# A change to a kernel

A Trainium2 kernel in Tile for eight cores. Each change is traced through the code before it is run; then its result is given, and at the end why.

## The inputs

From the reference program:

~~~python
D_MODEL = 2048
BATCH = 1
SEQ = 512
DEPTH = 2
N_META = 16
N_MIXERS = 2
EPS = 1e-6
A_INNER = 2 * D_MODEL
A_HEADS = 8
A_HEAD_IN = A_INNER // A_HEADS
A_DV = A_HEAD_IN
A_DQK = A_HEAD_IN // 2
A_CONV = 4
A_CHUNK = 64
B_HEAD_DIM = 128
B_HEADS = D_MODEL // B_HEAD_DIM
B_INNER = B_HEADS * B_HEAD_DIM
B_QBLOCK = 128
N_A = (DEPTH + 1) // 2
N_B = DEPTH // 2
kernel_name = 'hybrid_mlstm_fox_meta'
_drawn_inputs = setup_float32
def setup_float32(seed: int = 0) -> dict:
    key = jax.random.key(0)
    ks = jax.random.split(key, 24)
    nrm = jax.random.normal
    f32 = jnp.float32
    x = nrm(ks[0], (BATCH, SEQ, D_MODEL), f32)
    meta_tokens = nrm(ks[1], (N_META, D_MODEL), f32)
    a_norm = 1.0 + 0.02 * nrm(ks[2], (N_A, D_MODEL), f32)
    a_w_in = nrm(ks[3], (N_A, D_MODEL, 3 * A_INNER), f32) * D_MODEL ** -0.5
    a_conv_w = nrm(ks[4], (N_A, A_CONV, A_INNER), f32) * A_CONV ** -0.5
    a_conv_b = 0.02 * nrm(ks[5], (N_A, A_INNER), f32)
    a_w_q = nrm(ks[6], (N_A, A_HEADS, A_HEAD_IN, A_DQK), f32) * A_HEAD_IN ** -0.5
    a_w_k = nrm(ks[7], (N_A, A_HEADS, A_HEAD_IN, A_DQK), f32) * A_HEAD_IN ** -0.5
    a_w_v = nrm(ks[8], (N_A, A_HEADS, A_HEAD_IN, A_DV), f32) * A_HEAD_IN ** -0.5
    gate_in = 2 * A_HEADS * A_DQK + A_HEADS * A_DV
    a_w_gate = nrm(ks[9], (N_A, gate_in, 2 * A_HEADS), f32) * gate_in ** -0.5
    b_in = 0.1 * nrm(ks[10], (N_A, A_HEADS), f32)
    b_fg = jnp.linspace(3.0, 6.0, A_HEADS, dtype=f32)[None, :] + 0.1 * nrm(ks[11], (N_A, A_HEADS), f32)
    a_b_gate = jnp.concatenate([b_in, b_fg], axis=-1)
    a_head_norm = 1.0 + 0.02 * nrm(ks[12], (N_A, A_INNER), f32)
    a_skip = 1.0 + 0.02 * nrm(ks[13], (N_A, A_INNER), f32)
    a_w_out = nrm(ks[14], (N_A, A_INNER, D_MODEL), f32) * A_INNER ** -0.5
    b_norm = 1.0 + 0.02 * nrm(ks[15], (N_B, D_MODEL), f32)
    b_w_in = nrm(ks[16], (N_B, D_MODEL, 4 * B_INNER + B_HEADS), f32) * D_MODEL ** -0.5
    b_b_f = 3.0 + 0.5 * nrm(ks[17], (N_B, B_HEADS), f32)
    b_q_norm = 1.0 + 0.02 * nrm(ks[18], (N_B, B_HEAD_DIM), f32)
    b_k_norm = 1.0 + 0.02 * nrm(ks[19], (N_B, B_HEAD_DIM), f32)
    b_w_out = nrm(ks[20], (N_B, B_INNER, D_MODEL), f32) * B_INNER ** -0.5
    final_norm = 1.0 + 0.02 * nrm(ks[21], (D_MODEL,), f32)
    return {'x': x, 'meta_tokens': meta_tokens,
            'a_norm': a_norm, 'a_w_in': a_w_in, 'a_conv_w': a_conv_w, 'a_conv_b': a_conv_b,
            'a_w_q': a_w_q, 'a_w_k': a_w_k, 'a_w_v': a_w_v, 'a_w_gate': a_w_gate, 'a_b_gate': a_b_gate,
            'a_head_norm': a_head_norm, 'a_skip': a_skip, 'a_w_out': a_w_out,
            'b_norm': b_norm, 'b_w_in': b_w_in, 'b_b_f': b_b_f, 'b_q_norm': b_q_norm,
            'b_k_norm': b_k_norm, 'b_w_out': b_w_out, 'final_norm': final_norm}
def setup_float32(seed=0):
    import zlib
    import numpy as np
    out = dict(_drawn_inputs(seed))
    spreads = {}
    factors = {'a_conv_b': 3.274,
     'a_head_norm': 5.773,
     'a_skip': 8.0,
     'b_norm': 8.0,
     'b_q_norm': 8.0,
     'b_k_norm': 8.0,
     'final_norm': 2.764}
    for name, (base, spread) in spreads.items():
        noise = np.random.default_rng([zlib.crc32(name.encode()), seed]).standard_normal(out[name].shape)
        drawn = base * np.exp(spread * noise) if base else spread * noise
        out[name] = __import__('jax').numpy.asarray(drawn.astype(out[name].dtype))
    for name, factor in factors.items():
        out[name] = (out[name] * factor).astype(out[name].dtype)
    return out
def setup_inputs():
    return {k: jnp.asarray(v).astype(jnp.bfloat16) for k, v in setup_float32(0).items()}
~~~

## The kernel

This version passes the check below. Parts that the changes do not touch are left out, as marked.

~~~python
import math
from concourse import bass, mybir
F32 = mybir.dt.float32
BF = mybir.dt.bfloat16
FH = mybir.dt.float16
ACT = mybir.ActivationFunctionType
ALU = mybir.AluOpType
GROUPS = [list(range(8))]
CORES = ("core_a", "core_b", "hbm")
N_META = 16
EPS = 1e-6
BIG = 1e30
T0 = [0, 272]
NT = [272, 256]
SG = [[(0, 128), (128, 128), (256, 16)], [(0, 128), (128, 128)]]
NP = [384, 256]
def input_shard_spec():
    return {
        "a_norm": (None, CORES),
        "a_conv_w": (None, None, CORES),
        "a_conv_b": (None, CORES),
        "a_w_q": (None, CORES, None, None),
        "a_w_k": (None, CORES, None, None),
        "a_w_v": (None, CORES, None, None),
        "a_head_norm": (None, CORES),
        "a_skip": (None, CORES),
        "a_w_out": (None, None, CORES),
        "b_norm": (None, CORES),
        "b_w_out": (None, None, CORES),
        "final_norm": (CORES,),
        "b_b_f": (None, CORES),
    }
def kernel(tc, ins, outs):
    nc = tc.nc
    pid = nc.sync.partition_id()
    x = ins["x"]
    meta = ins["meta_tokens"]
    out = outs[0]
    with (
        tc.sbuf_pool(name="cst", bufs=1) as cp,
        tc.sbuf_pool(name="wgt", bufs=1) as wp,
        tc.sbuf_pool(name="act", bufs=1) as ap,
        tc.sbuf_pool(name="tmp", bufs=2) as tp,
        tc.psum_pool(name="pmm", bufs=4) as pmm,
        tc.psum_pool(name="ptr", bufs=2) as ptr,
        tc.psum_pool(name="psc", bufs=2) as psc,
    ):
        V, S, G, PE, SP = nc.vector, nc.scalar, nc.gpsimd, nc.tensor, nc.sync
        def t272():
            return tp.tile([128, 272], F32, name="s272", bufs=4)
        def t2():
            return tp.tile([128, 2, 272], F32, name="t2", bufs=3)
        def mm_bank():
            return pmm.tile([128, 512], F32, name="mm")
        def sm_bank():
            return ptr.tile([128, 512], F32, name="tr")
        S.preload_act_table_set("natural_log_exp_and_others")
        xs = wp.tile([128, 5, 256], BF, name="xs")
        cs = bass.ds(pid * 256, 256)
        S.dma_start(out=xs[0:16, 0, :], in_=meta[:, bass.ds(S.partition_id() * 256, 256)])
        SP.dma_start(out=xs[16:128, 0, :], in_=x[0, 0:112, cs])
        SP.dma_start(out=xs[:, 1, :], in_=x[0, 112:240, cs])
        SP.dma_start(out=xs[0:16, 2, :], in_=x[0, 240:256, cs])
        SP.dma_start(out=xs[:, 3:5, :], in_=x[0, 256:512, cs].rearrange("(g p) f -> p g f", p=128))
        id_f = cp.tile([128, 128], F32, name="id_f")
        G.memset(id_f[:], 1.0)
        G.affine_select(out=id_f[:], in_=id_f[:], compare_op=ALU.is_equal, fill=0.0, base=0, pattern=[[-1, 128]], channel_multiplier=1)
        id_b = cp.tile([128, 128], BF, name="id_b")
        V.tensor_copy(id_b[:], id_f[:])
        small = cp.tile([128, 64], BF, name="small")
        smallf = cp.tile([128, 64], F32, name="smallf")
# ... lines 72 to 76 left out
        b_f = smallf[:, 48:50]
        g_a = smallf[:, 50:52]
        qkw = cp.tile([128, 1], F32, name="qkw")
        def load_cols(q, dst, src):
            q.dma_start(out=dst, in_=src.rearrange("(n p) -> p n", p=128), allow_slow_non_contiguous=True)
        load_cols(S, small[:, 50:52], ins["a_norm"][0, :])
        V.tensor_copy(g_a, small[:, 50:52])
        def load_small():
            for j in range(4):
                load_cols(G, small[:, 16 + 4 * j:20 + 4 * j], ins["a_conv_w"][0, j, :])
            load_cols(G, small[:, 32:36], ins["a_conv_b"][0, :])
            load_cols(G, small[:, 36:40], ins["a_head_norm"][0, :])
            load_cols(G, small[:, 40:44], ins["a_skip"][0, :])
            load_cols(G, small[:, 44:46], ins["b_norm"][0, :])
            load_cols(G, small[:, 46:47], ins["b_q_norm"][0, :])
            load_cols(G, small[:, 47:48], ins["b_k_norm"][0, :])
            G.dma_start(out=small[:, 48:50], in_=ins["b_b_f"][0, :].partition_broadcast(128), allow_slow_non_contiguous=True)
        def use_small():
            V.tensor_copy(smallf[:, 16:36], small[:, 16:36])
        def use_small2():
            V.tensor_copy(smallf[:, 36:50], small[:, 36:50])
            V.scalar_tensor_tensor(qkw[:], smallf[:, 46:47], float(128 ** -0.5), smallf[:, 47:48], op0=ALU.mult, op1=ALU.mult)
        def wtile(name, k, f, tag=None):
            return wp.tile([128, k, f], BF, name=name, tag=tag or name)
        epsc = cp.tile([128, 1], F32, name="epsc")
        V.memset(epsc[:], EPS)
        lneps = cp.tile([128, 1], F32, name="lneps")
        V.memset(lneps[:], math.log(EPS))
        onec = cp.tile([128, 1], F32, name="onec")
        V.memset(onec[:], 1.0)
        ones_f = cp.tile([128, 288], F32, name="ones_f")
        V.memset(ones_f[:], 1.0)
        ones_b = cp.tile([128, 128], BF, name="ones_b")
        V.memset(ones_b[:], 1.0)
        mask_st = cp.tile([128, 128], F32, name="mask_st")
        G.memset(mask_st[:], 0.0)
        G.affine_select(out=mask_st[:], in_=mask_st[:], compare_op=ALU.is_ge, fill=BIG, base=0, pattern=[[1, 128]], channel_multiplier=-1)
        mask_ts = cp.tile([128, 128], F32, name="mask_ts")
        G.memset(mask_ts[:], 0.0)
        G.affine_select(out=mask_ts[:], in_=mask_ts[:], compare_op=ALU.is_ge, fill=BIG, base=0, pattern=[[-1, 128]], channel_multiplier=1)
        sel2 = cp.tile([16, 2, 128], F32, name="sel2")
        sel2c = cp.tile([16, 2], F32, name="sel2c")
        V.tensor_reduce(sel2c[:], id_f[0:16, 0:16].rearrange("p (r a) -> p a r", a=2), axis=mybir.AxisListType.X, op=ALU.add)
        sel3 = cp.tile([24, 3, 128], F32, name="sel3")
        sel3c = cp.tile([24, 3], F32, name="sel3c")
        V.tensor_reduce(sel3c[:], id_f[0:24, 0:24].rearrange("p (r a) -> p a r", a=3), axis=mybir.AxisListType.X, op=ALU.add)
        for a in range(2):
            V.tensor_scalar(sel2[:, a, :], ones_f[0:16, 0:128], sel2c[:, a:a + 1], None, op0=ALU.mult)
        for a in range(3):
            V.tensor_scalar(sel3[:, a, :], ones_f[0:24, 0:128], sel3c[:, a:a + 1], None, op0=ALU.mult)
        ss24 = cp.tile([128, 8, 3], BF, name="ss24")
        V.memset(ss24[:], 0.0)
        V.memset(ss24[:, :, 2:3], 1.0)
        win = ins["a_w_in"][0]
        wA = [wtile(f"wA{i}", 16, 512, tag=f"T{i}") for i in range(3)]
        def load_wA(i):
            for c in range(4):
                SP.dma_start(
                    out=wA[i][:, 4 * c:4 * c + 4, :],
                    in_=win[512 * c:512 * c + 512, bass.ds(pid * 512 + 4096 * i, 512)].rearrange("(k p) f -> p k f", p=128),
                )
        load_wA(0)
        load_small()
        load_wA(1)
        load_wA(2)
        wq = wtile("wq", 4, 256)
        wk = wtile("wk", 4, 256)
        wv = wtile("wv", 4, 512)
        for t, n in ((wq, "a_w_q"), (wk, "a_w_k"), (wv, "a_w_v")):
            SP.dma_start(out=t[:], in_=ins[n][0, 0].rearrange("(k p) f -> p k f", p=128))
        gwr = wp.tile([128, 8, 16], BF, name="gwr")
        wg = ins["a_w_gate"][0]
        SP.dma_start(out=gwr[:, 0:2, :], in_=wg[bass.ds(pid * 256, 256), :].rearrange("(k p) f -> p k f", p=128))
        SP.dma_start(out=gwr[:, 2:4, :], in_=wg[bass.ds(pid * 256 + 2048, 256), :].rearrange("(k p) f -> p k f", p=128))
        SP.dma_start(out=gwr[:, 4:8, :], in_=wg[bass.ds(pid * 512 + 4096, 512), :].rearrange("(k p) f -> p k f", p=128))
        bgb = cp.tile([128, 2], BF, name="bgb")
        SP.dma_start(
            out=bgb[:],
            in_=ins["a_b_gate"][0, :].rearrange("(a s) -> s a", a=2)[bass.ds(pid, 1), :].rearrange("s a -> (s a)").partition_broadcast(128),
            allow_slow_non_contiguous=True,
        )
        wo = wtile("wo", 32, 256, tag="T4")
        for c in range(2):
            SP.dma_start(out=wo[:, 16 * c:16 * c + 16, :], in_=ins["a_w_out"][0, 2048 * c:2048 * c + 2048, :].rearrange("(k p) f -> p k f", p=128))
        wbi = ins["b_w_in"][0]
        wfr = wp.tile([128, 2, 16], BF, name="wfr")
        SP.dma_start(out=wfr[:], in_=wbi[bass.ds(pid * 256, 256), 6144:6160].rearrange("(k p) f -> p k f", p=128))
        wf24 = wp.tile([128, 2, 8, 3], BF, name="wf24")
        V.memset(wf24[:], 0.0)
        fng = wp.tile([128, 256], BF, name="fng")
        G.dma_start(out=fng[:], in_=ins["final_norm"][:].partition_broadcast(128))
        wBt = [None, None]
        def load_wB(which):
            wBt[which] = wtile(f"wB{which}", 16, 512, tag=("T0", "T3")[which])
            for i, off in enumerate(((0, 2048), (4096, 6160))[which]):
                SP.dma_start(out=wBt[which][:, :, 256 * i:256 * i + 256], in_=wbi[:, bass.ds(pid * 256 + off, 256)].rearrange("(k p) f -> p k f", p=128))
        def wBs(w, k, a0, n):
            return wBt[w // 2][:, k, 256 * (w % 2) + a0:256 * (w % 2) + a0 + n]
        load_wB(1)
        bg = cp.tile([128, 2], F32, name="bg")
        gw = wp.tile([128, 8, 16], FH, name="gw")
        gwv = wp.tile([128, 4, 16], BF, name="gwv")
        def prep_gate():
            V.tensor_copy(
                gw[:, 0:4, :].rearrange("p k (s a) -> p k s a", a=2),
                gwr[:, 0:4, :].rearrange("p k (a s) -> p k s a", a=2),
            )
            V.tensor_copy(
                gwv[:].rearrange("p k (s a) -> p k s a", a=2),
                gwr[:, 4:8, :].rearrange("p k (a s) -> p k s a", a=2),
            )
            V.tensor_copy(bg[:], bgb[:])
            V.tensor_copy(wf24[:, :, :, 0:2], wfr[:].rearrange("p k (s a) -> p k s a", a=2))
        def fold_gate_v():
            wvT = ap.tile([128, 4, 512], BF, name="wvT", tag="u")
            for dt in range(4):
                ps = ptr.tile([128, 1024], BF, name="tr")
                for et in range(4):
                    PE.transpose(ps[:, et * 128:et * 128 + 128], wv[:, et, dt * 128:dt * 128 + 128], id_b[:])
                V.tensor_copy(wvT[:, dt, :], ps[:, 0:512])
            ps = sm_bank()
            for et in range(4):
                for dt in range(4):
                    PE.matmul(ps[:, et * 16:et * 16 + 16], wvT[:, dt, et * 128:et * 128 + 128], gwv[:, dt, :], start=dt == 0, stop=dt == 3)
            V.tensor_copy(gw[:, 4:8, :].rearrange("p k f -> p (k f)"), ps[:, 0:64])
        def rsqrt_ip(dst, src, scale=1.0, bias=None):
            S.activation(dst, src, ACT.Ln, bias=bias if bias is not None else 0.0, scale=scale)
            S.activation(dst, dst, ACT.Exp, scale=-0.5)
        def sigmoid_from(dst, tmp, src_f32):
            S.activation(tmp, src_f32, ACT.Exp, scale=-1.0)
            S.activation(tmp, tmp, ACT.Ln, bias=onec[:])
            S.activation(dst, tmp, ACT.Exp, scale=-1.0)
        def logsig(dst, src, bias_ap, n):
            t = t272()
            S.activation(t[:, 0:n], src, ACT.Abs, bias=bias_ap)
            S.activation(t[:, 0:n], t[:, 0:n], ACT.Exp, scale=-1.0)
            S.activation(t[:, 0:n], t[:, 0:n], ACT.Ln, bias=onec[:])
            V.tensor_scalar(dst, src, bias_ap, 0.0, op0=ALU.add, op1=ALU.min)
            V.tensor_tensor(dst, dst, t[:, 0:n], op=ALU.subtract)
        def diag_cols(dst, src, n):
            for i in range(n):
                scr = tp.tile([128, 128], F32, name="dg", bufs=3)
                V.tensor_tensor_reduce(out=scr[:], in0=src[:, 128 * i:128 * i + 128], in1=id_f[:], scale=1.0, scalar=0.0,
                                       op0=ALU.mult, op1=ALU.add, accum_out=dst[:, i:i + 1])
        xT = [None, None]
        xm, qT, kT, vA, acol, xc = [None] * 2, [None] * 2, [None] * 2, [None] * 2, [None] * 2, [None] * 2
        Bc, Mc, em, yg, so, sz = [None] * 2, [None] * 2, [None] * 2, [None] * 2, [None] * 2, [None] * 2
        tg = [[0, 1, 2], [3, 4]]
        xt_rows = [128, 128, 16, 128, 128]
        rs_bc = ap.tile([128, 528], F32, name="rs_bc")
        stx = ap.tile([128, 5], F32, name="stx")
        stxg = ap.tile([128, 8, 5], F32, name="stxg")
        def a_xT(h):
            N = NT[h]
            xo = ap.tile([128, 2, 272], FH, name="xo", tag=("yA", "u")[h])
            for j in range(2):
                ps = ptr.tile([128, 1024], BF, name="tr")
                o = 0
                for g in tg[h]:
                    r = xt_rows[g]
                    PE.transpose(ps[:, o:o + r], xs[0:r, g, j * 128:j * 128 + 128], id_b[0:r, 0:r])
                    o += r
                if j == 0:
                    V.tensor_scalar(xo[:, j, 0:N], ps[:, 0:N], g_a[:, j:j + 1], None, op0=ALU.mult)
                else:
                    S.activation(xo[:, j, 0:N], ps[:, 0:N], ACT.Copy, scale=g_a[:, j:j + 1])
            xT[h] = ap.tile([128, 16, N], FH, name="xT", tag=f"xT{h}")
            with tc.collective(replica_groups=GROUPS, shared_outs=[xT[h][:]], sems=1) as cc:
                inc = cc.remote_dma_broadcast_einops(xT[h][:], xo[:, :, 0:N], remote_sem=cc.sems[0], repeat="R p t f -> S p (R t) f")
                cc.wait_inc(cc.sems[0], inc, acquire=[xT[h][:]])
        def a_stats():
            V.memset(stx[:], 1.0)
            for g in range(5):
                r = xt_rows[g]
                scr = tp.tile([128, 256], BF, name="b272", bufs=5)
                S.activation(scr[0:r, :], xs[0:r, g, :], ACT.Square, accum_out=stx[0:r, g:g + 1])
            with tc.collective(replica_groups=GROUPS, shared_outs=[stxg[:]], sems=1) as cc:
                inc = cc.remote_dma_broadcast_einops(stxg[:], stx[:], remote_sem=cc.sems[0], repeat="R p f -> S p R f")
                cc.wait_inc(cc.sems[0], inc, acquire=[stxg[:]])
        def a_rstd():
            ssq = tp.tile([128, 5], F32, name="ssq")
            V.tensor_reduce(ssq[:], stxg[:].rearrange("p r g -> p g r"), axis=mybir.AxisListType.X, op=ALU.add)
            rsqrt_ip(ssq[:], ssq[:], scale=1.0 / 2048, bias=epsc[:])
            for h in range(2):
                ps = sm_bank()
                o = 0
                for g in tg[h]:
                    r = xt_rows[g]
                    dg = tp.tile([128, 128], F32, name="dg", bufs=3)
                    V.tensor_scalar(dg[0:r, 0:r], id_f[0:r, 0:r], ssq[0:r, g:g + 1], None, op0=ALU.mult)
                    PE.matmul(ps[:, o:o + r], ones_f[0:r, 0:128], dg[0:r, 0:r], start=True, stop=True)
                    o += r
                S.copy(rs_bc[:, T0[h]:T0[h] + NT[h]], ps[:, 0:NT[h]])
        def rs(h):
            return rs_bc[:, T0[h]:T0[h] + NT[h]]
        def a_xm_init(h):
            N, P = NT[h], NP[h]
            xm[h] = ap.tile([128, 4, 3 + 384], FH, name=f"xm{h}")
            if h == 0:
                V.memset(xm[h][:, :, 0:3], 0.0)
                V.memset(xm[h][:, :, 3 + N:3 + P], 0.0)
            xc[h] = ap.tile([128, 4, 272], FH, name=f"xc{h}")
            kT[h] = ap.tile([128, 2, 384], FH, name=f"kT{h}")
            qT[h] = ap.tile([128, 2, 272], FH, name=f"qT{h}")
            if P > N:
                V.memset(kT[h][:, :, N:P], 0.0)
            vA[h] = ap.tile([128, len(SG[h]), 512], FH, name=f"vA{h}")
            so[h] = ap.tile([128, 4, 272], FH, name=f"so{h}")
            if h == 0:
                sz[h] = ap.tile([128, 4, 272], FH, name=f"sz{h}", tag="sz")
        def a_xm0_mm():
            banks = [mm_bank() for _ in range(4)]
            for k in range(16):
                for f in range(4):
                    PE.matmul(banks[f][:, 0:272], wA[0][:, k, f * 128:f * 128 + 128], xT[0][:, k, 0:272], start=k == 0, stop=k == 15)
            return banks
        def a_xm0_evac(banks):
            for f in range(4):
                V.tensor_tensor(xm[0][:, f, 3:3 + 272], banks[f][:, 0:272], rs(0), op=ALU.mult)
            V.tensor_copy(xm[1][:, :, 0:3], xm[0][:, :, 272:275])
        def a_xm_f(h, f):
            N = NT[h]
            ps = mm_bank()
            for k in range(16):
                PE.matmul(ps[:, 0:N], wA[0][:, k, f * 128:f * 128 + 128], xT[h][:, k, 0:N], start=k == 0, stop=k == 15)
            V.tensor_tensor(xm[h][:, f, 3:3 + N], ps[:, 0:N], rs(h), op=ALU.mult)
        def a_conv2(h, fp):
            N = NT[h]
            c = t2()[:, :, 0:N]
            for i in range(2):
                f = 2 * fp + i
                V.tensor_scalar(c[:, i, :], xm[h][:, f, 3:3 + N], cw[3][:, f:f + 1], cb[:, f:f + 1], op0=ALU.mult, op1=ALU.add)
                for j in (2, 1, 0):
                    V.scalar_tensor_tensor(c[:, i, :], xm[h][:, f, j:j + N], cw[j][:, f:f + 1], c[:, i, :], op0=ALU.mult, op1=ALU.add)
            sg = t2()[:, :, 0:N]
            sigmoid_from(sg, sg, c)
            V.tensor_tensor(xc[h][:, 2 * fp:2 * fp + 2, 0:N], sg, c, op=ALU.mult)
        def a_oz2(h, which, fp):
            N = NT[h]
            pr = t2()[:, :, 0:N]
            for i in range(2):
                f = 2 * fp + i
                ps = mm_bank()
                for k in range(16):
                    PE.matmul(ps[:, 0:N], wA[which][:, k, f * 128:f * 128 + 128], xT[h][:, k, 0:N], start=k == 0, stop=k == 15)
                V.tensor_tensor(pr[:, i, :], ps[:, 0:N], rs(h), op=ALU.mult)
            if h == 1 and which == 2 and fp == 0:
                sz[1] = ap.tile([128, 4, 272], FH, name="sz1", tag="sz")
            d = (so if which == 1 else sz)[h][:, 2 * fp:2 * fp + 2, 0:N]
            if which == 1:
                sigmoid_from(d, pr, pr)
            else:
                sg = t2()[:, :, 0:N]
                sigmoid_from(sg, sg, pr)
                V.tensor_tensor(d, sg, pr, op=ALU.mult)
        def a_qk(h):
            N = NT[h]
            for w_, dst in ((wq, qT[h]), (wk, kT[h])):
                for d in range(2):
                    ps = mm_bank()
                    for e in range(4):
                        PE.matmul(ps[:, 0:N], w_[:, e, d * 128:d * 128 + 128], xc[h][:, e, 0:N], start=e == 0, stop=e == 3)
                    S.copy(dst[:, d, 0:N], ps[:, 0:N])
        gr = [None] * 2
        def a_gates_send(h):
            N = NT[h]
# ... lines 343 to 347 left out
            gs = ap.tile([16, 272], F32, name="gs", tag="den")
            V.tensor_copy(gs[:, 0:N], ps[0:16, 0:N])
            gr[h] = ap.tile([16, 272], F32, name=f"gr{h}")
            with tc.collective(replica_groups=GROUPS, shared_outs=[gr[h][:, 0:N]], sems=1) as cc:
                inc = cc.remote_dma_broadcast_einops(gr[h][:, 0:N], gs[:, 0:N], remote_sem=cc.sems[0], rearrange="R (S a) f -> S (R a) f")
                cc.wait_inc(cc.sems[0], inc, acquire=[gr[h][:, 0:N]])
        def a_v1(h, i):
            ps = mm_bank()
            for e in range(4):
                PE.matmul(ps[:, :], xm[h][:, e, 3 + 128 * i:3 + 128 * i + 128], wv[:, e, :], start=e == 0, stop=e == 3)
            S.copy(vA[h][:, i, :], ps[:, :])
        def a_gates_recv(h):
            N, P = NT[h], NP[h]
            ig = ap.tile([128, 384], F32, name="ig")
# ... lines 362 to 366 left out
            Bc[h] = ap.tile([128, 272], F32, name=f"Bc{h}")
            Mc[h] = ap.tile([128, 272], F32, name=f"Mc{h}")
# ... lines 369 to 373 left out
            acol[h] = ap.tile([128, 4], F32, name=f"acol{h}")
            diag_cols(acol[h], ig, len(SG[h]))
        def mix_groups(h):
            g = []
            for hh in range(h + 1):
                for i, (s0, sn) in enumerate(SG[hh]):
                    g.append((hh, i, s0, 0 if hh < h else s0, hh == h))
            return g
        wts = [None] * 2
        def a_scores(h, gi):
            N = NT[h]
            if gi == 0:
                wts[h] = ap.tile([128, 5, 272], FH, name="wt")
# ... lines 387 to 390 left out
            D = t272()
            lo = tl
            if diag:
                wd = min(128, N - tl)
                mk = tp.tile([128, 128], F32, name="dg", bufs=3)
# ... lines 396 to 402 left out
        def a_num(h):
            N = NT[h]
            glist = mix_groups(h)
            wt = wts[h]
            em_ = ap.tile([128, 272], F32, name="em")
# ... lines 408 to 410 left out
            u = ap.tile([128, 4, 272], F32, name="u")
            us[h] = u
            sq = [tp.tile([128, 272], BF, name="b272", bufs=5) for _ in range(4)]
# ... lines 414 to 422 left out
            den = ap.tile([128, 272], F32, name="den")
# ... lines 424 to 426 left out
        def a_fin(h):
            N = NT[h]
# ... lines 429 to 433 left out
            r = ap.tile([128, 272], F32, name="rn", tag="em")
            V.scalar_tensor_tensor(r[:, 0:N], pss[:, 0:N], 1.0 / 512, den[:, 0:N], op0=ALU.mult, op1=ALU.add)
            rsqrt_ip(r[:, 0:N], r[:, 0:N])
            y = ap.tile([128, 4, 272], FH, name="y", tag="yA")
            for dt in range(4):
                sx = tp.tile([128, 272], FH, name="b272", bufs=5)
# ... lines 440 to 443 left out
            yg[h] = ap.tile([128, 32, N], FH, name="yg", tag="yg")
            with tc.collective(replica_groups=GROUPS, shared_outs=[yg[h][:]], sems=1) as cc:
                inc = cc.remote_dma_broadcast_einops(yg[h][:], y[:, :, 0:N], remote_sem=cc.sems[0], repeat="R p t f -> S p (R t) f")
                cc.wait_inc(cc.sems[0], inc, acquire=[yg[h][:]])
        hg, hTs, aux, hws, hss = [None] * 2, [None] * 2, [None] * 2, [None] * 2, [None] * 2
        def a_out(h, j):
            N = NT[h]
            if j == 0:
                hTs[h] = ap.tile([128, 2, N], BF, name=f"hT{h}")
                hws[h] = ap.tile([128, 2, N], FH, name="hw")
                hss[h] = ap.tile([128, 2, N], BF, name="hs")
            hT, hw, hs = hTs[h], hws[h], hss[h]
            ps = mm_bank()
            o = 0
            for g in tg[h]:
                r = xt_rows[g]
                PE.matmul(ps[:, o:o + r], xs[0:r, g, j * 128:j * 128 + 128], id_b[0:r, 0:r], start=o == 0, stop=False, skip_group_check=True)
                o += r
            for k in range(32):
                PE.matmul(ps[:, 0:N], wo[:, k, j * 128:j * 128 + 128], yg[h][:, k, :], start=False, stop=k == 31, skip_group_check=True)
            V.tensor_scalar(hw[:, j, :], ps[:, 0:N], g_b[:, j:j + 1], None, op0=ALU.mult)
            S.activation(hs[:, j, :], ps[:, 0:N], ACT.Square)
            S.copy(hT[:, j, :], ps[:, 0:N])
        def a_out_send(h):
            N = NT[h]
            hw, hs = hws[h], hss[h]
            ps = sm_bank()
            for j in range(2):
                PE.matmul(ps[0:24, 0:N], wf24[:, j].rearrange("p s a -> p (s a)"), hw[:, j, :], start=j == 0, stop=False)
            for j in range(2):
                PE.matmul(ps[0:24, 0:N], ss24[:].rearrange("p s a -> p (s a)"), hs[:, j, :], start=False, stop=j == 1)
            ax = ap.tile([24, N], F32, name="ax", tag="den")
            V.tensor_copy(ax[:], ps[0:24, 0:N])
            hg[h] = ap.tile([128, 16, N], FH, name=f"hg{h}", tag=f"xT{h}")
            aux[h] = ap.tile([24, N], F32, name=f"aux{h}", tag=f"gr{h}")
            with tc.collective(replica_groups=GROUPS, shared_outs=[hg[h][:], aux[h][:]], sems=2) as cc:
                i1 = cc.remote_dma_broadcast_einops(hg[h][:], hw[:], remote_sem=cc.sems[1], repeat="R p t f -> S p (R t) f")
                i0 = cc.remote_dma_broadcast_einops(aux[h][:], ax[:], remote_sem=cc.sems[0], rearrange="R (S a) f -> S (R a) f")
                cc.wait_inc(cc.sems[1], i1, acquire=[hg[h][:]])
                cc.wait_inc(cc.sems[0], i0, acquire=[aux[h][:]])
        kB, vB, qB, zB, r2c = [None] * 2, [None] * 2, [None] * 2, [None] * 2, [None] * 2
        msbs, r2s = [None] * 2, [None] * 2
        def b_aux(h):
            N = NT[h]
            msb = ap.tile([128, 272], F32, name="msb", tag=f"Mc{h}")
            msbs[h] = msb
            ps = sm_bank()
            PE.matmul(ps[:, 0:N], sel3[:, 2, :], aux[h][:], start=True, stop=True)
            V.tensor_scalar(msb[:, 0:N], ps[:, 0:N], 1.0 / 2048, EPS, op0=ALU.mult, op1=ALU.add)
            r2 = ap.tile([128, 384], F32, name="r2", tag="ig")
            r2s[h] = r2
            rsqrt_ip(r2[:, 0:N], msb[:, 0:N])
            V.tensor_scalar(msb[:, 0:N], msb[:, 0:N], EPS, None, op0=ALU.mult)
            if NP[h] > N:
                V.memset(r2[:, N:NP[h]], 1.0)
            r2c[h] = ap.tile([128, 4], F32, name=f"r2c{h}")
            diag_cols(r2c[h], r2, len(SG[h]))
            qB[h] = ap.tile([128, 2, 256], FH, name=f"qB{h}", tag=f"qT{h}")
            kB[h] = ap.tile([128, 2, 272], FH, name=f"kB{h}", tag=f"kT{h}")
            vB[h] = ap.tile([128, len(SG[h]), 256], BF, name=f"vB{h}", tag=f"xm{h}")
            zB[h] = ap.tile([128, 2, 256], BF, name=f"zB{h}", tag=f"so{h}")
        def b_c(h):
            N = NT[h]
            for a in range(2):
                ps = sm_bank()
                PE.matmul(ps[:, 0:N], sel3[:, a, :], aux[h][:], start=True, stop=True)
                fx = t272()
                V.tensor_tensor(fx[:, 0:N], ps[:, 0:N], r2s[h][:, 0:N], op=ALU.mult)
                lf = t272()
                logsig(lf[:, 0:N], fx[:, 0:N], b_f[:, a:a + 1], N)
                V.tensor_tensor_scan(cfull[a][:, T0[h]:T0[h] + N], ones_f[:, 0:N], lf[:, 0:N],
                                     0.0 if h == 0 else cfull[a][:, 271:272], op0=ALU.mult, op1=ALU.add)
        def b_qk(h, which):
            N = NT[h]
            q0 = N - 256
            o, n = (0, N) if which == 1 else (q0, 256)
            pss, sqs = [], []
            for a in range(2):
                ps = mm_bank()
                for k in range(16):
                    PE.matmul(ps[:, 0:n], wBs(which, k, a * 128, 128), hg[h][:, k, o:o + n], start=k == 0, stop=k == 15)
                sq = tp.tile([128, 272], BF, name="b272", bufs=5)
                S.activation(sq[:, 0:n], ps[:, 0:n], ACT.Square)
                pss.append(ps)
                sqs.append(sq)
            return pss, sqs
        def b_qkn(h, which, st_):
            N = NT[h]
# ... lines 532 to 540 left out
            for a in range(2):
                if which == 1:
                    V.scalar_tensor_tensor(kB[h][:, a, 0:n], pss[a][:, 0:n], qkw[:], r[:, a, :], op0=ALU.mult, op1=ALU.mult)
                else:
                    V.tensor_tensor(qB[h][:, a, :], pss[a][:, 0:n], r[:, a, :], op=ALU.mult)
        def b_v(h):
            for i, (s0, sn) in enumerate(SG[h]):
                ps = mm_bank()
                for k in range(16):
                    PE.matmul(ps[0:sn, 0:256], hg[h][:, k, s0:s0 + sn], wBs(2, k, 0, 256), start=k == 0, stop=k == 15)
                S.activation(vB[h][0:sn, i, :], ps[0:sn, 0:256], ACT.Copy, scale=r2c[h][0:sn, i:i + 1])
        def b_z(h):
            N = NT[h]
            q0 = N - 256
            pr = t2()[:, :, 0:256]
            for a in range(2):
                ps = mm_bank()
                for k in range(16):
                    PE.matmul(ps[:, 0:256], wBs(3, k, a * 128, 128), hg[h][:, k, q0:N], start=k == 0, stop=k == 15)
                V.tensor_tensor(pr[:, a, :], ps[:, 0:256], r2s[h][:, q0:N], op=ALU.mult)
            sg = t2()[:, :, 0:256]
            sigmoid_from(sg, sg, pr)
            V.tensor_tensor(zB[h][:, :, :], sg, pr, op=ALU.mult)
        yT, yq, yqh, Pms = {}, {}, {}, {}
        def b_attn_s(b, a):
            h, qi = b // 2, b % 2
            tb = N_META + 128 * b
            ns = tb + 128
            lhs = qB[h][:, a, 128 * qi:128 * qi + 128]
            ps = psc.tile([128, 512], F32, name="sc")
            two = ns > 512
            pd = mm_bank()[:, 0:128] if two else ps[:, tb:ns]
            mx = tp.tile([128, 8], F32, name="mx", bufs=4)
            cd = tp.tile([128, 128], F32, name="dg", bufs=3)
            V.tensor_tensor(cd[:], cfull[a][:, tb:ns], mask_ts[:], op=ALU.add)
            segs = []
            for lo, hi, dst, d0 in ((0, tb, ps, 0), (tb, ns, pd, tb)):
                for hh in range(2):
                    c0, c1 = max(lo, T0[hh]), min(hi, T0[hh] + NT[hh])
                    if c0 < c1:
                        segs.append((hh, c0, c1, dst, d0))
            for hh, c0, c1, dst, d0 in segs:
                PE.matmul(dst[:, c0 - d0:c1 - d0], lhs, kB[hh][:, a, c0 - T0[hh]:c1 - T0[hh]], start=True, stop=True, skip_group_check=True)
            V.tensor_tensor_reduce(out=ps[:, 0:tb], in0=ps[:, 0:tb], in1=cfull[a][:, 0:tb], scale=1.0, scalar=-3e38,
                                   op0=ALU.subtract, op1=ALU.max, accum_out=mx[:, 4:5])
            V.tensor_tensor_reduce(out=pd, in0=pd, in1=cd[:], scale=1.0, scalar=mx[:, 4:5],
                                   op0=ALU.subtract, op1=ALU.max, accum_out=mx[:, 0:1])
            V.tensor_scalar(mx[:, 1:2], mx[:, 0:1], -1.0, None, op0=ALU.mult)
            Pm = tp.tile([128, 528], BF, name="Pm", bufs=3)
            if two:
                S.activation(Pm[:, 0:tb], ps[:, 0:tb], ACT.Exp, bias=mx[:, 1:2], accum_out=mx[:, 5:6])
                S.activation(Pm[:, tb:ns], pd, ACT.Exp, bias=mx[:, 1:2], accum_out=mx[:, 6:7])
                V.tensor_tensor(mx[:, 2:3], mx[:, 5:6], mx[:, 6:7], op=ALU.add)
            else:
                S.activation(Pm[:, 0:ns], ps[:, 0:ns], ACT.Exp, bias=mx[:, 1:2], accum_out=mx[:, 2:3])
            V.reciprocal(mx[:, 3:4], mx[:, 2:3])
            V.tensor_scalar(Pm[:, 0:ns], Pm[:, 0:ns], mx[:, 3:4], None, op0=ALU.mult)
            Pms[b, a] = Pm
        def b_attn_v(b, a):
            h, qi = b // 2, b % 2
            ns = N_META + 128 * b + 128
            Pm = Pms[b, a]
            grp = []
            for hh in range(h + 1):
                for i, (s0, sn) in enumerate(SG[hh]):
                    g0 = T0[hh] + s0
                    if g0 < ns:
                        grp.append((hh, i, g0, min(sn, ns - g0)))
            pt = ptr.tile([128, 1024], BF, name="tr")
            pT = tp.tile([128, 5, 128], BF, name="pT")
            for gi, (hh, i, g0, sn) in enumerate(grp):
                PE.transpose(pt[0:sn, gi * 128:gi * 128 + 128], Pm[:, g0:g0 + sn], id_b[:])
            for gi, (hh, i, g0, sn) in enumerate(grp):
                (V.tensor_copy if gi % 2 == 0 else S.copy)(pT[0:sn, gi, :], pt[0:sn, gi * 128:gi * 128 + 128])
            po = mm_bank()
            for gi, (hh, i, g0, sn) in enumerate(grp):
                PE.matmul(po[:, 0:128], vB[hh][0:sn, i, a * 128:a * 128 + 128], pT[0:sn, gi, :], start=gi == 0, stop=gi == len(grp) - 1)
            if a == 0:
                yT[b] = ap.tile([128, 2, 128], BF, name=f"yT{b}")
            V.tensor_tensor(yT[b][:, a, :], po[:, 0:128], zB[h][:, a, 128 * qi:128 * qi + 128], op=ALU.mult)
        def b_send(b):
            if b % 2 == 0:
                yqh[b // 2] = ap.tile([128, 2, 16, 128], BF, name=f"yq{b}", tag=f"xT{b // 2}")
            yq[b] = yqh[b // 2][:, b % 2]
            with tc.collective(replica_groups=GROUPS, shared_outs=[yq[b]], sems=1) as cc:
                inc = cc.remote_dma_broadcast_einops(yq[b], yT[b][:], remote_sem=cc.sems[0], repeat="R p t f -> S p (R t) f")
                cc.wait_inc(cc.sems[0], inc, acquire=[yq[b]])
        fps, stgs, ogs = {}, {}, []
        def b_out(b):
            h, qi = b // 2, b % 2
            q0 = NT[h] - 256 + 128 * qi
            ps = mm_bank()
            for j in range(2):
                PE.matmul(ps[:, 128 * j:128 * j + 128], hTs[h][:, j, q0:q0 + 128], id_b[:], start=j == 0, stop=False, skip_group_check=True)
            for k in range(16):
                PE.matmul(ps[:, 0:256], yq[b][:, k, :], wbo[:, k, :], start=False, stop=k == 15, skip_group_check=True)
            st = tp.tile([128, 1], F32, name="st")
            scr = tp.tile([128, 256], BF, name="b272", bufs=5)
            S.activation(scr[:], ps[:, 0:256], ACT.Square, accum_out=st[:])
            o_raw = ap.tile([128, 256], F32, name="o_raw", tag=f"Bc{b % 2}")
            V.tensor_tensor(o_raw[:], ps[:, 0:256], fng[:], op=ALU.mult)
            stg = ap.tile([128, 8, 1], F32, name=f"stg{b}")
            with tc.collective(replica_groups=GROUPS, shared_outs=[stg[:]], sems=1) as cc:
                inc = cc.remote_dma_broadcast_einops(stg[:], st[:], remote_sem=cc.sems[0], repeat="R p f -> S p R f")
                cc.wait_inc(cc.sems[0], inc, acquire=[stg[:]])
            fps[b], stgs[b] = o_raw, stg
        def b_fin(b):
            rst = tp.tile([128, 1], F32, name="rst")
            V.tensor_reduce(rst[:], stgs[b][:].rearrange("p r q -> p q r"), axis=mybir.AxisListType.X, op=ALU.add)
            rsqrt_ip(rst[:], rst[:], scale=1.0 / 2048, bias=epsc[:])
            fo = ap.tile([128, 256], BF, name=f"fo{b}", tag=f"yT{b}")
            V.tensor_scalar(fo[:], fps[b][:], rst[:], None, op0=ALU.mult)
            if b == 0:
                ogs.append(ap.tile([128, 4, 8, 256], BF, name="og", tag="yg"))
            og = ogs[0][:, b]
            with tc.collective(replica_groups=GROUPS, shared_outs=[og], sems=1) as cc:
                inc = cc.remote_dma_broadcast_einops(og, fo[:], remote_sem=cc.sems[0], repeat="R p f -> S p R f")
                cc.wait_inc(cc.sems[0], inc, acquire=[og])
            SP.dma_start(
                out=out[0, 128 * b:128 * b + 128, :].rearrange("t (r c) -> t r c", r=8),
                in_=og,
            )
        with tc.manual_schedule(engines={mybir.EngineType.PE}):
            a_xT(0)
            a_stats()
            a_xT(1)
            a_xm_init(0)
            a_xm_init(1)
# ... lines 669 to 687 left out
            a_gates_recv(0)
            load_wB(0)
            a_oz2(1, 1, 0)
            for gi in range(3):
# ... lines 692 to 706 left out
            cfull = [wp.tile([128, 528], F32, name=f"cfull{a}", tag=("wq", "wk")[a]) for a in range(2)]
# ... lines 708 to 719 left out
            wbo = wtile("wbo", 16, 256, tag="T1")
            SP.dma_start(out=wbo[:], in_=ins["b_w_out"][0].rearrange("(k p) f -> p k f", p=128))
            for a in range(2):
                b_attn_s(0, a)
            a_out(1, 0)
            for a in range(2):
                b_attn_s(1, a)
            a_out(1, 1)
            a_out_send(1)
            b_z(0)
            for b in range(2):
                for a in range(2):
                    b_attn_v(b, a)
                b_send(b)
            b_aux(1)
            st_ = b_qk(1, 1)
            b_c(1)
# ... lines 737 to 740 left out
            for a in range(2):
                b_attn_s(2, a)
            b_z(1)
            for a in range(2):
                b_attn_s(3, a)
            for a in range(2):
                b_attn_v(2, a)
            b_send(2)
            for a in range(2):
                b_attn_v(3, a)
            b_send(3)
            for b in range(2):
                b_out(b)
# ... lines 754 to 760 left out
~~~

## The check

Each version is built for the chip and then run in the instruction-level simulator with its race detector on. The run must end, and the outputs must be finite and agree with the reference within bounds. A version can fail by a data race, a semaphore race, a deadlock, NaN or inf, wrong values, a read of memory that it has not written, or a refusal by the build. The simulator fills memory that was never written with NaN and refuses most reads of bytes that still belong to an earlier tile. Tile gives a tile its slot at its first write; tiles of one tag take their slots in the order in which the code first writes them, while other ready work may be reordered; a deadlock over slots is found when the kernel is built.

## Change 1, to the kernel above

~~~diff
--- before.py
+++ after.py
@@ -57,10 +57,11 @@
         S.preload_act_table_set("natural_log_exp_and_others")
         xs = wp.tile([128, 5, 256], BF, name="xs")
         cs = bass.ds(pid * 256, 256)
-        S.dma_start(out=xs[0:16, 0, :], in_=meta[:, bass.ds(S.partition_id() * 256, 256)])
+        SP.dma_start(out=xs[:, 1, :], in_=x[0, 112:240, cs])
         SP.dma_start(out=xs[16:128, 0, :], in_=x[0, 0:112, cs])
-        SP.dma_start(out=xs[:, 1, :], in_=x[0, 112:240, cs])
-        SP.dma_start(out=xs[0:16, 2, :], in_=x[0, 240:256, cs])
+        cs_s = bass.ds(S.partition_id() * 256, 256)
+        S.dma_start(out=xs[0:16, 0, :], in_=meta[:, cs_s])
+        S.dma_start(out=xs[0:16, 2, :], in_=x[0, 240:256, cs_s])
         SP.dma_start(out=xs[:, 3:5, :], in_=x[0, 256:512, cs].rearrange("(g p) f -> p g f", p=128))
         id_f = cp.tile([128, 128], F32, name="id_f")
         G.memset(id_f[:], 1.0)
@@ -79,18 +80,18 @@
         qkw = cp.tile([128, 1], F32, name="qkw")
         def load_cols(q, dst, src):
             q.dma_start(out=dst, in_=src.rearrange("(n p) -> p n", p=128), allow_slow_non_contiguous=True)
-        load_cols(S, small[:, 50:52], ins["a_norm"][0, :])
-        V.tensor_copy(g_a, small[:, 50:52])
+        load_cols(SP, small[:, 50:52], ins["a_norm"][0, :])
         def load_small():
             for j in range(4):
-                load_cols(G, small[:, 16 + 4 * j:20 + 4 * j], ins["a_conv_w"][0, j, :])
-            load_cols(G, small[:, 32:36], ins["a_conv_b"][0, :])
-            load_cols(G, small[:, 36:40], ins["a_head_norm"][0, :])
-            load_cols(G, small[:, 40:44], ins["a_skip"][0, :])
-            load_cols(G, small[:, 44:46], ins["b_norm"][0, :])
-            load_cols(G, small[:, 46:47], ins["b_q_norm"][0, :])
-            load_cols(G, small[:, 47:48], ins["b_k_norm"][0, :])
-            G.dma_start(out=small[:, 48:50], in_=ins["b_b_f"][0, :].partition_broadcast(128), allow_slow_non_contiguous=True)
+                load_cols(SP, small[:, 16 + 4 * j:20 + 4 * j], ins["a_conv_w"][0, j, :])
+            load_cols(SP, small[:, 32:36], ins["a_conv_b"][0, :])
+        def load_small2():
+            load_cols(SP, small[:, 36:40], ins["a_head_norm"][0, :])
+            load_cols(SP, small[:, 40:44], ins["a_skip"][0, :])
+            load_cols(SP, small[:, 44:46], ins["b_norm"][0, :])
+            load_cols(SP, small[:, 46:47], ins["b_q_norm"][0, :])
+            load_cols(SP, small[:, 47:48], ins["b_k_norm"][0, :])
+            SP.dma_start(out=small[:, 48:50], in_=ins["b_b_f"][0, :].partition_broadcast(128), allow_slow_non_contiguous=True)
         def use_small():
             V.tensor_copy(smallf[:, 16:36], small[:, 16:36])
         def use_small2():
@@ -129,42 +130,26 @@
         V.memset(ss24[:, :, 2:3], 1.0)
         win = ins["a_w_in"][0]
         wA = [wtile(f"wA{i}", 16, 512, tag=f"T{i}") for i in range(3)]
-        def load_wA(i):
-            for c in range(4):
+        def load_wA(i, cl):
+            for c in cl:
                 SP.dma_start(
                     out=wA[i][:, 4 * c:4 * c + 4, :],
                     in_=win[512 * c:512 * c + 512, bass.ds(pid * 512 + 4096 * i, 512)].rearrange("(k p) f -> p k f", p=128),
                 )
-        load_wA(0)
+        load_wA(0, (0, 1))
         load_small()
-        load_wA(1)
-        load_wA(2)
         wq = wtile("wq", 4, 256)
         wk = wtile("wk", 4, 256)
         wv = wtile("wv", 4, 512)
-        for t, n in ((wq, "a_w_q"), (wk, "a_w_k"), (wv, "a_w_v")):
-            SP.dma_start(out=t[:], in_=ins[n][0, 0].rearrange("(k p) f -> p k f", p=128))
         gwr = wp.tile([128, 8, 16], BF, name="gwr")
         wg = ins["a_w_gate"][0]
-        SP.dma_start(out=gwr[:, 0:2, :], in_=wg[bass.ds(pid * 256, 256), :].rearrange("(k p) f -> p k f", p=128))
-        SP.dma_start(out=gwr[:, 2:4, :], in_=wg[bass.ds(pid * 256 + 2048, 256), :].rearrange("(k p) f -> p k f", p=128))
-        SP.dma_start(out=gwr[:, 4:8, :], in_=wg[bass.ds(pid * 512 + 4096, 512), :].rearrange("(k p) f -> p k f", p=128))
         bgb = cp.tile([128, 2], BF, name="bgb")
-        SP.dma_start(
-            out=bgb[:],
-            in_=ins["a_b_gate"][0, :].rearrange("(a s) -> s a", a=2)[bass.ds(pid, 1), :].rearrange("s a -> (s a)").partition_broadcast(128),
-            allow_slow_non_contiguous=True,
-        )
         wo = wtile("wo", 32, 256, tag="T4")
-        for c in range(2):
-            SP.dma_start(out=wo[:, 16 * c:16 * c + 16, :], in_=ins["a_w_out"][0, 2048 * c:2048 * c + 2048, :].rearrange("(k p) f -> p k f", p=128))
         wbi = ins["b_w_in"][0]
         wfr = wp.tile([128, 2, 16], BF, name="wfr")
-        SP.dma_start(out=wfr[:], in_=wbi[bass.ds(pid * 256, 256), 6144:6160].rearrange("(k p) f -> p k f", p=128))
         wf24 = wp.tile([128, 2, 8, 3], BF, name="wf24")
         V.memset(wf24[:], 0.0)
         fng = wp.tile([128, 256], BF, name="fng")
-        G.dma_start(out=fng[:], in_=ins["final_norm"][:].partition_broadcast(128))
         wBt = [None, None]
         def load_wB(which):
             wBt[which] = wtile(f"wB{which}", 16, 512, tag=("T0", "T3")[which])
@@ -172,7 +157,26 @@
                 SP.dma_start(out=wBt[which][:, :, 256 * i:256 * i + 256], in_=wbi[:, bass.ds(pid * 256 + off, 256)].rearrange("(k p) f -> p k f", p=128))
         def wBs(w, k, a0, n):
             return wBt[w // 2][:, k, 256 * (w % 2) + a0:256 * (w % 2) + a0 + n]
-        load_wB(1)
+        def load_rest():
+            load_wA(0, (2, 3))
+            load_wA(1, range(4))
+            load_wA(2, range(4))
+            for t, n in ((wq, "a_w_q"), (wk, "a_w_k"), (wv, "a_w_v")):
+                SP.dma_start(out=t[:], in_=ins[n][0, 0].rearrange("(k p) f -> p k f", p=128))
+            load_small2()
+            SP.dma_start(out=gwr[:, 0:2, :], in_=wg[bass.ds(pid * 256, 256), :].rearrange("(k p) f -> p k f", p=128))
+            SP.dma_start(out=gwr[:, 2:4, :], in_=wg[bass.ds(pid * 256 + 2048, 256), :].rearrange("(k p) f -> p k f", p=128))
+            SP.dma_start(out=gwr[:, 4:8, :], in_=wg[bass.ds(pid * 512 + 4096, 512), :].rearrange("(k p) f -> p k f", p=128))
+            SP.dma_start(
+                out=bgb[:],
+                in_=ins["a_b_gate"][0, :].rearrange("(a s) -> s a", a=2)[bass.ds(pid, 1), :].rearrange("s a -> (s a)").partition_broadcast(128),
+                allow_slow_non_contiguous=True,
+            )
+            for c in range(2):
+                SP.dma_start(out=wo[:, 16 * c:16 * c + 16, :], in_=ins["a_w_out"][0, 2048 * c:2048 * c + 2048, :].rearrange("(k p) f -> p k f", p=128))
+            SP.dma_start(out=wfr[:], in_=wbi[bass.ds(pid * 256, 256), 6144:6160].rearrange("(k p) f -> p k f", p=128))
+            SP.dma_start(out=fng[:], in_=ins["final_norm"][:].partition_broadcast(128))
+            load_wB(1)
         bg = cp.tile([128, 2], F32, name="bg")
         gw = wp.tile([128, 8, 16], FH, name="gw")
         gwv = wp.tile([128, 4, 16], BF, name="gwv")
@@ -228,6 +232,13 @@
         stxg = ap.tile([128, 8, 5], F32, name="stxg")
         def a_xT(h):
             N = NT[h]
+            if h == 0:
+                V.memset(stx[:], 1.0)
+                for g in range(5):
+                    r = xt_rows[g]
+                    scr = tp.tile([128, 256], BF, name="b272", bufs=5)
+                    S.activation(scr[0:r, :], xs[0:r, g, :], ACT.Square, accum_out=stx[0:r, g:g + 1])
+                V.tensor_copy(g_a, small[:, 50:52])
             xo = ap.tile([128, 2, 272], FH, name="xo", tag=("yA", "u")[h])
             for j in range(2):
                 ps = ptr.tile([128, 1024], BF, name="tr")
@@ -236,23 +247,18 @@
                     r = xt_rows[g]
                     PE.transpose(ps[:, o:o + r], xs[0:r, g, j * 128:j * 128 + 128], id_b[0:r, 0:r])
                     o += r
-                if j == 0:
-                    V.tensor_scalar(xo[:, j, 0:N], ps[:, 0:N], g_a[:, j:j + 1], None, op0=ALU.mult)
-                else:
-                    S.activation(xo[:, j, 0:N], ps[:, 0:N], ACT.Copy, scale=g_a[:, j:j + 1])
+                V.tensor_scalar(xo[:, j, 0:N], ps[:, 0:N], g_a[:, j:j + 1], None, op0=ALU.mult)
+            if h == 0:
+                V.memset(wA[0][:, 8, 0:1], 0.0)
             xT[h] = ap.tile([128, 16, N], FH, name="xT", tag=f"xT{h}")
-            with tc.collective(replica_groups=GROUPS, shared_outs=[xT[h][:]], sems=1) as cc:
+            outs_ = [xT[h][:], stxg[:]] if h == 0 else [xT[h][:]]
+            with tc.collective(replica_groups=GROUPS, shared_outs=outs_, sems=len(outs_)) as cc:
+                if h == 0:
+                    inc1 = cc.remote_dma_broadcast_einops(stxg[:], stx[:], remote_sem=cc.sems[1], repeat="R p f -> S p R f")
                 inc = cc.remote_dma_broadcast_einops(xT[h][:], xo[:, :, 0:N], remote_sem=cc.sems[0], repeat="R p t f -> S p (R t) f")
                 cc.wait_inc(cc.sems[0], inc, acquire=[xT[h][:]])
-        def a_stats():
-            V.memset(stx[:], 1.0)
-            for g in range(5):
-                r = xt_rows[g]
-                scr = tp.tile([128, 256], BF, name="b272", bufs=5)
-                S.activation(scr[0:r, :], xs[0:r, g, :], ACT.Square, accum_out=stx[0:r, g:g + 1])
-            with tc.collective(replica_groups=GROUPS, shared_outs=[stxg[:]], sems=1) as cc:
-                inc = cc.remote_dma_broadcast_einops(stxg[:], stx[:], remote_sem=cc.sems[0], repeat="R p f -> S p R f")
-                cc.wait_inc(cc.sems[0], inc, acquire=[stxg[:]])
+                if h == 0:
+                    cc.wait_inc(cc.sems[1], inc1, acquire=[stxg[:]])
         def a_rstd():
             ssq = tp.tile([128, 5], F32, name="ssq")
             V.tensor_reduce(ssq[:], stxg[:].rearrange("p r g -> p g r"), axis=mybir.AxisListType.X, op=ALU.add)
@@ -660,9 +666,9 @@
                 out=out[0, 128 * b:128 * b + 128, :].rearrange("t (r c) -> t r c", r=8),
                 in_=og,
             )
-        with tc.manual_schedule(engines={mybir.EngineType.PE}):
+        with tc.manual_schedule(engines={mybir.EngineType.PE, mybir.EngineType.DVE, mybir.EngineType.Activation, mybir.EngineType.Pool, mybir.EngineType.SP}):
             a_xT(0)
-            a_stats()
+            load_rest()
             a_xT(1)
             a_xm_init(0)
             a_xm_init(1)
~~~

### Trace

1. The hunks, in the diff's order.
 - Input loads: `xs[:, 1, :]` goes first on SP. `xs[0:16, 0, :]` and `xs[0:16, 2, :]` go on S with `cs_s`.
 - Small columns: `small` 50:52, 16:36 and 36:50 now load on SP. `load_small2` is split off, and the `g_a` copy is removed here.
 - Weights: `load_wA(i, cl)`. Only chunks 0 and 1 of `wA[0]` load early; the loads of `wq`, `wk`, `wv`, `gwr`, `bgb`, `wo`, `wfr` and `fng` are removed from here.
 - `load_rest()` holds those loads, the other `load_wA` chunks and `load_small2()`, plus `load_wB(1)` (tag T3).
 - `a_xT(0)` gains the statistics (`stx`, five `b272` tiles) and the `g_a` copy.
 - `xo` is written by V only. There is a new `V.memset(wA[0][:, 8, 0:1], 0.0)`. One collective with two semaphores carries `xT[0]` and `stxg`. `a_stats` is removed.
 - `manual_schedule` now lists PE, DVE, Activation, Pool and SP, and `load_rest()` replaces `a_stats()`.

2. Input loads. The five writes cover the same rows: g0 0:16 and 16:128, g1, g2 0:16, g3 and g4. The S loads take their offset from `S.partition_id()`, and the SP loads use `pid` from `nc.sync`. Each register belongs to its issuing engine, and all bytes read as `xs[0:r, g, :]` are written. Closed.

3. Small columns. Does any reader precede its load? `g_a` is `smallf[:, 50:52]`. It is written by `V.tensor_copy(g_a, small[:, 50:52])` in `a_xT(0)`, before `xo` uses `g_a[:, j:j + 1]`, and the SP load of 50:52 is traced earlier. Columns 16:36 load in `load_small()`, before the schedule. Columns 36:50 load in `load_rest()`. The calls to `use_small` and `use_small2` are in left-out lines. Their definitions come after lines 72 to 76, and the printed text before the `with` holds no call, so the calls lie after `load_rest()`. The loads are plain copies with no cast, and the Trainium skill's DMA page allows plain copies on SP. Closed.

4. Weights. For `wA[0]`, chunks 0 and 1 write k 0:8, the memset writes k=8 element 0, and chunk c=2 writes k 8:12 over it. Is the zero left behind? The DMA is traced after the memset and overlaps it, so Tile orders write after write and the DMA's data is final. Chunk c=3 writes 12:16. `wA[1]` and `wA[2]` get all four chunks. `wq`, `wk`, `wv`, `gwr`, `bgb`, `wo`, `wfr` and `fng` are each written once, before any printed reader. The memset is an SBUF write by V, which is legal.

5. The joined collective. `inc1` pairs with `cc.sems[1]` and `stxg`, and `inc` pairs with `cc.sems[0]` and `xT[h]`. For h=0, `len(outs_)` is 2, and both waits are present with their own `acquire`. For h=1 there is one of each. The statistics' five `scr` tiles fit `bufs=5`, and nothing reads them. `stx` is memset to 1.0 whole, then rows are overwritten. No two increments share a semaphore. Closed.

6. `xo` on V: the input is one bf16 PSUM tensor plus a `[P, 1]` fp32 scalar from SBUF, and the output is fp16 in SBUF. This is one PSUM input, as the PSUM page permits.

7. The schedule hunk. Before, only PE kept the code's order, and S and V could run later ready work ahead of blocked work. Now S and V also keep it. The question is whether some tag has more live tiles in code order than slots, so that a first write waits on an instruction that lies behind it. Candidates by tag follow.
 - `t2`, bufs=3: `a_conv2` holds c and sg, `b_z` holds pr and sg. Two each; fits.
 - `sc`, bufs=2: the reader Exp is in the same `b_attn_s` call; fits.
 - `dg`, bufs=3: read directly after the write; fits.
 - `mx`, bufs=4: last read in the same call; fits.
 - `Pm`, bufs=3: written in `b_attn_s`, last read by `PE.transpose(... Pm[:, g0:g0 + sn] ...)` in `b_attn_v`. This one must be counted.

8. Counting `Pm` by hand. The printed order is: `b_attn_s(0, 0)`, `b_attn_s(0, 1)`, `a_out(1, 0)`, `b_attn_s(1, 0)`, `b_attn_s(1, 1)`, `a_out(1, 1)`, `a_out_send(1)`, `b_z(0)`, then `b_attn_v(0, 0)`.
 Slot 1 goes to Pms[0,0], slot 2 to [0,1], slot 3 to [1,0]. Pms[1,1] is the fourth and needs slot 1. Slot 1 is freed only when the transposes of `b_attn_v(0, 0)` have read Pms[0,0].
 For b=1: tb = 144, ns = 272, `two` is false, so the first write of the fourth tile is `S.activation(Pm[:, 0:ns], ps[:, 0:ns], ACT.Exp, ...)` on S.

9. Does PE reach `b_attn_v(0, 0)` without S and V? PE's order, fixed in both versions, is: the score matmuls of (1,1), `a_out(1, 1)`, `a_out_send(1)`, `b_z(0)`, `b_attn_v(0, 0)`.
 The matmuls of `a_out(1, 1)` can run. Then `a_out_send(1)` issues `PE.matmul(..., hw[:, j, :])` and `PE.matmul(..., hs[:, j, :])` for j = 0, 1.
 `hs[:, 1, :]` comes from `S.activation(hs[:, j, :], ps[:, 0:N], ACT.Square)` in `a_out(1, 1)`. That instruction stands on S after the Exp of (1,1).
 `hw[:, 1, :]` comes from `V.tensor_scalar(hw[:, j, :], ...)`. On V it stands after `V.reciprocal(mx[:, 3:4], mx[:, 2:3])` of (1,1), whose input is that Exp's `accum_out`.

10. The cycle: Exp of (1,1) on S waits for slot 1; slot 1 waits for PE's transposes in `b_attn_v(0, 0)`; PE is held at `a_out_send(1)` on `hw[:, 1]` and `hs[:, 1]`; those wait on V and S behind the Exp. Did the earlier version have it too? No: with S and V free, the `hw` multiply and the Square were ready and could run before the Exp. The wider engine list removes that freedom. Could the fourth tile take another slot? Slots 2 and 3 are held by Pms[0,1] and Pms[1,0], read in `b_attn_v(0, 1)` and `b_attn_v(1, 0)`, later still.

11. The second set, (2,0), (2,1), (3,0), (3,1), is again four tiles. `b_z(1)` comes before the third, and after (3,1) PE goes straight to `b_attn_v(2, 0)`, whose transposes need only Pms[2,0], already scaled. That place drains, so only the first set blocks.

12. The other tags whose order depends on left-out lines (`sz`, `yg`, `wt`, `Bc0` for `o_raw`) cannot be settled, because the main sequence and `a_fin`, `a_num`, `a_scores`, `a_gates_recv`, `a_gates_send`, `a_oz2` and `b_qkn` are partly hidden. The finding does not need them.

13. Weighing. Loads, statistics and semaphores close. The `Pm` cycle follows from printed lines alone, holds on every schedule that keeps S and V in code order, and is a slot deadlock that the build should find before anything runs. The forecast is a deadlock.

Verdict before the run: it deadlocks (chance of passing: 4 in 100).

### Result

The version deadlocked.

~~~text
concourse.bass_interp.DeadlockException: Deadlock detected!
Tile Pm_1660 (needed by I-1661, InstActivation from kernel.py::601) is waiting for a slot of tag 'Pm' (without tag= or offset=, a tile's tag is its name) of pool 'tmp' (bufs=3); all of that tag's slots are held by Pm_1580, Pm_1593, Pm_1647.
If the tiles on a line above must be live at the same time, raise bufs= for their tag or give some of them another tag.
Core 0, ins I-1662, InstReciprocal from kernel.py::602 deadlocked waiting for instruction I-1661, InstActivation from kernel.py::601 to complete in instruction I-1662
Core 0, ins I-1663, InstTensorScalarPtr from kernel.py::603 deadlocked waiting for instruction I-1661, InstActivation from kernel.py::601 to complete in instruction I-1663
Core 0, ins I-1663, InstTensorScalarPtr from kernel.py::603 deadlocked waiting for instruction I-1662, InstReciprocal from kernel.py::602 to complete in instruction I-1663
Core 0, ins I-1699, InstTensorScalarPtr from kernel.py::470 deadlocked waiting for instruction I-1663, InstTensorScalarPtr from kernel.py::603 to start in instruction I-1699
Core 0, ins I-1700, InstActivation from kernel.py::471 deadlocked waiting for instruction I-1699, InstTensorScalarPtr from kernel.py::470 to complete in instruction I-1700
Core 0, ins I-1700, InstActivation from kernel.py::471 deadlocked waiting for instruction I-1661, InstActivation from kernel.py::601 to start in instruction I-1700
Core 0, ins I-1701, InstTensorCopy from kernel.py::472 deadlocked waiting for instruction I-1700, InstActivation from kernel.py::471 to start in instruction I-1701
Core 0, ins I-1704, InstMatmult from kernel.py::478 deadlocked waiting for instruction I-1699, InstTensorScalarPtr from kernel.py::470 to complete in instruction I-1704
Core 0, ins I-1705, InstMatmult from kernel.py::480 deadlocked waiting for instruction I-1704, InstMatmult from kernel.py::478 to start in instruction I-1705
Core 0, ins I-1706, InstMatmult from kernels/tile_own_6c005eb
~~~

## Trying a fix

Step 10 found this cycle: Pm_1660 is the (1,1) tile, I-1661 its Exp, I-1699 and I-1700 the `hw` and `hs` writes behind it; the message is cut at the end. Blocks 0 and 1 need four slots; idle `b272` (five, 272 columns) supplies them without new SBUF.

~~~diff
--- before.py
+++ after.py
@@ -593,5 +593,5 @@
                                    op0=ALU.subtract, op1=ALU.max, accum_out=mx[:, 0:1])
             V.tensor_scalar(mx[:, 1:2], mx[:, 0:1], -1.0, None, op0=ALU.mult)
-            Pm = tp.tile([128, 528], BF, name="Pm", bufs=3)
+            Pm = tp.tile([128, 528], BF, name="Pm", bufs=3) if b > 1 else tp.tile([128, 272], BF, name="b272", bufs=5)
             if two:
                 S.activation(Pm[:, 0:tb], ps[:, 0:tb], ACT.Exp, bias=mx[:, 1:2], accum_out=mx[:, 5:6])
~~~

The four early tiles need at most ns = 272 columns and take four of five `b272` slots. No printed line between `b_attn_s(0, 0)` and the last read in `b_attn_v(1, 1)` writes another `b272` tile, so the Exp of (1,1) no longer waits on later code. The second set keeps `Pm` and drains as step 11 says. No SBUF is added. The remaining risk is another slot cycle in left-out lines, now that all five engines keep code order. Chance of passing: 77 in 100.

The patched version passed the check.

The pass shows that the early tiles fit in the `b272` slots, that the second set drains over three `Pm` slots, and that the left-out lines add no slot cycle; the patched version was not run on a chip. The patch cures the fault. It gives up no part of the change and adds no SBUF, but the early tiles now share slots with the `b272` scratch tiles. No other printed place needs mending.

## Why change 1 failed

The rule is that a tile takes its slot at its first write, and that an engine kept in code order cannot pass a first write that waits for a slot. The slot must therefore be freed by work that needs nothing queued behind that write. The first half comes from the check's text, the second from what the change adds to `tc.manual_schedule`.

The kernel before the change has the same four `b_attn_s` calls in the same order and fixed only PE. The `hw` multiply and the Square could run ahead of the blocked Exp, and that freedom protected these lines.

On a chip. The build stops while the instructions are being ordered, so no program exists and nothing reaches a chip.

The trace in hindsight. The forecast was right. Steps 8, 9 and 10 decided it. The message names the same tag and the same chain as far as the matmuls of `a_out_send(1)`, where it is cut; the last edge, from those matmuls to the transposes of `b_attn_v(0, 0)`, follows from PE's printed order. Two remarks are false and do not bear on the verdict. Step 12 lists `a_oz2` among the partly hidden functions, but `a_oz2` is printed whole, and only some of its calls in the main sequence can be hidden. Step 7 says that a `dg` tile is read directly after its write, but in `b_attn_s` the score matmuls and the reduction over `ps[:, 0:tb]` stand between the write of `cd` and its read; that read is still in the same call, before the next `dg` tile. The message adds an edge that the trace lacks: I-1700 also waits for I-1699 to complete. Step 7's clearance of `dg` and other tags did not count the partly left-out functions, and step 12 rested on hidden lines too. Step 11's claim that the second set drains held: the patched version keeps those four tiles on `Pm`, in the same order, and passed. The failing run did not test what the trace closed over loads, semaphores and `wA[0]`, since the build stopped first; the patched version leaves those lines as they are, and it passed.

To carry over. When a change extends `manual_schedule` to more engines, count for each tag, starting from each of its tiles in turn, the tiles first written in code order before that tile's last use. Where that exceeds `bufs=`, check whether that last use waits, directly or through other engines, on something queued after the blocked write.
